# A change to a kernel

A Trainium2 kernel in Tile. Each change is traced through the code before it is run; then its result is given, and at the end why.

## The inputs

From the reference program:

~~~python
D_MODEL = 1024
BATCH = 1
SEQ = 256
DEPTH = 1
N_HEADS = 8
HEAD_DIM = 128
ATTN_WIDTH = N_HEADS * HEAD_DIM
ROPE_THETA = 10000.0
IDX_HEADS = 8
IDX_DIM = 64
IDX_TOPK_MAX = 256
Q_BLOCK = 32
SGU_GROUPS = 8
SGU_WIDTH = 1024
SGU_GROUP_DIM = SGU_WIDTH // SGU_GROUPS
CHUNK = 128
N_GROUPS = 4
EXPERTS_PER_GROUP = 8
N_EXPERTS = N_GROUPS * EXPERTS_PER_GROUP
TOP_K_INNER = 2
D_EXPERT = 256
NORM_EPS = 1e-6
SPLIT_SIZES = (ATTN_WIDTH, ATTN_WIDTH, ATTN_WIDTH,
               IDX_HEADS * IDX_DIM, IDX_DIM, IDX_HEADS,
               SGU_WIDTH, SGU_WIDTH,
               D_MODEL, D_MODEL)
D_IN_PROJ = sum(SPLIT_SIZES)
HEAD_DIM_2 = 64
A_HEADS = 4
B_HEADS = 4
C_HEADS = 8
C_KV_HEADS = 2
A_W = A_HEADS * HEAD_DIM_2
B_W = B_HEADS * HEAD_DIM_2
C_QW = C_HEADS * HEAD_DIM_2
C_KVW = C_KV_HEADS * HEAD_DIM_2
N_BRANCH = 3
IN_SIZES = (A_W, A_W, A_W, B_W, B_W, B_W, B_HEADS, C_QW, C_KVW, C_KVW, D_MODEL, D_MODEL, D_MODEL)
IN_COLS = sum(IN_SIZES)
MOBA_BLOCK = 256
def setup_inputs(seed=0):
    out = dict(first_inputs(seed))
    for name, value in second_inputs(seed + 1).items():
        if name != "x":
            out[name + "_2"] = value
    return out
def setup_inputs(seed=0):
    import zlib
    import numpy as np
    out = dict(_drawn_inputs(seed))
    spreads = {}
    factors = {'sgu_norm_g': 2.796,
     'b_router_group': 4.862,
     'b_router_expert': 3.831,
     'ln1_2': 2.712,
     'sinks_2': 5.041,
     'conv_b_2': 3.824,
     'ln2_2': 3.273}
    for name, (base, spread) in spreads.items():
        noise = np.random.default_rng([zlib.crc32(name.encode()), seed]).standard_normal(out[name].shape)
        drawn = base * np.exp(spread * noise) if base else spread * noise
        out[name] = __import__('jax').numpy.asarray(drawn.astype(out[name].dtype))
    for name, factor in factors.items():
        out[name] = (out[name] * factor).astype(out[name].dtype)
    return out
~~~

## The kernel

This version passes the check below. Parts that the changes do not touch are left out, as marked.

~~~python
import math
from contextlib import ExitStack, contextmanager
from collections import deque
import numpy as np
import concourse.bass as bass
import concourse.tile as tile
from concourse import mybir
from concourse.masks import make_identity
F32 = mybir.dt.float32
F32R = mybir.dt.float32r
BF16 = mybir.dt.bfloat16
I32 = mybir.dt.int32
U32 = mybir.dt.uint32
AF = mybir.ActivationFunctionType
OP = mybir.AluOpType
AX = mybir.AxisListType
P = 128
S = 256
NT = 2
D = 1024
KD = 8
# ... lines 22 to 26 left out
UNIT = 1024
class Ring:
    def __init__(self, nc):
        self.nc = nc
        self.units = []
        self.free = deque()
# ... lines 33 to 40 stand in the diff
            self.free.append((pool, tag, width, last))
        self.pump()
    def pump(self):
        while self.free and self.nload < len(self.units):
            slot = self.free.popleft()
            pool, tag, width, last = slot
# ... lines 47 to 58 left out
    def take(self):
        i = self.ntake
        self.ntake += 1
        return self.live[i][0], i
    def done(self, i):
        _, slot, left = self.live.pop(i)
        left[0] -= 1
        if left[0] == 0:
            self.free.append(slot)
            self.pump()
# ... lines 69 to 73 left out
def _build(ctx, tc, nc, a, out):
    consts = ctx.enter_context(tc.tile_pool(name="consts", bufs=1))
    psum = ctx.enter_context(tc.tile_pool(name="psum", bufs=1, space=bass.MemoryType.PSUM))
    dram = ctx.enter_context(tc.tile_pool(name="dram", bufs=1, space=bass.MemoryType.DRAM))
    big = ctx.enter_context(tc.tile_pool(name="big", bufs=1))
    def mm(shape, name="mm"):
        return psum.tile(shape, F32, name=name, tag="mm", bufs=4)
    def sm(shape, name="sm"):
        return psum.tile(shape, F32, name=name, tag="sm", bufs=4)
    def blk(n, shape, name, dt=F32):
        return big.tile(shape, dt, name=name, tag=f"B{n}", bufs=1)
    ring = Ring(nc)
    ring.add(a["u_in0"], 1024, 4)
    n_kiwi = 1
    ring.add(a["u_kw"], 576, 1)
    ring.add(a["u_in"], 1024, 56)
    ring.add(a["u_wa"], 1024, 8)
    ring.add(a["u_wb"], 1024, 8)
    ring.add(a["u_wout"], 1024, 8)
# ... lines 93 to 100 stand in the diff
    ring.add(a["u_mlp"], 1024, 66)
    turn = [0]
    def split(wt, n):
        w = turn[0] % 3
# ... lines 105 to 111 stand in the diff
        return wh, wl
    def dense_a(xh, xl, pss, k0, nk, kt, c0, n, stride):
        wt, i = ring.take()
        wh, wl = split(wt, nk * stride)
        ring.done(i)
        order = [(kk, t) for kk in range(nk) for t in range(NT)]
        if k0 + nk == kt:
            order = [(kk, t) for t in range(NT) for kk in range(nk)]
        for kk, t in order:
            k = k0 + kk
            rh = wh[:, kk * stride + c0:kk * stride + c0 + n]
            rl = wl[:, kk * stride + c0:kk * stride + c0 + n]
            lh = xh[:, k, t * P:(t + 1) * P]
            ll = xl[:, k, t * P:(t + 1) * P]
            nc.tensor.matmul(pss[t], lh, rh, start=(k == 0), stop=False)
            nc.tensor.matmul(pss[t], lh, rl, start=False, stop=False)
            nc.tensor.matmul(pss[t], ll, rh, start=False, stop=(k == kt - 1))
        return wh, wl
    def mat_b(ps, xh, xl, wh, wl, c, k, kt, first=True):
        nc.tensor.matmul(ps, wh[:, c:c + P], xh[:, k, :], start=(k == 0 and first), stop=False, skip_group_check=True)
        nc.tensor.matmul(ps, wh[:, c:c + P], xl[:, k, :], start=False, stop=False, skip_group_check=True)
        nc.tensor.matmul(ps, wl[:, c:c + P], xh[:, k, :], start=False, stop=(k == kt - 1), skip_group_check=True)
    def hilo(hi, lo, src):
        nc.scalar.activation(hi, src, AF.Copy)
        nc.vector.tensor_tensor(lo, src, hi.bitcast(F32), op=OP.subtract)
    def evac_scaled(dst, ps, sc, eng):
        if eng:
            nc.vector.tensor_scalar(dst, ps, sc, None, op0=OP.mult)
        else:
            nc.scalar.activation(dst, ps, AF.Copy, scale=sc)
    def rms_scale(dst, ss):
        n = ss.shape[-1]
        ms = consts.tile([P, n], F32, name="ms", tag=f"ms{n}", bufs=2)
        nc.vector.tensor_scalar(ms, ss, 1.0 / D, EPS, op0=OP.mult, op1=OP.add)
        nc.gpsimd.tensor_tensor(dst, ms, mhalf[:, :n], op=OP.pow)
    h = big.tile([P, NT, D], F32, name="h", tag="h", bufs=1)
    p3s = ExitStack()
    p3 = p3s.enter_context(tc.tile_pool(name="p3", bufs=1, side="right"))
    g1s = ExitStack()
    gap = g1s.enter_context(tc.tile_pool(name="gap1", bufs=1))
    def bcast(src, n):
        return bass.AP(tensor=src.tensor, offset=0, ap=[[0, P], [1, n]])
    warm = consts.tile([P, P], BF16, name="warm")
# ... lines 155 to 160 stand in the diff
    for i in range(4):
        nc.sync.dma_start(xn[:, 2 * i:2 * i + 2, :], a["xT"][:, 2 * i:2 * i + 2, :])
        if i < 3:
            ring.add_slots(big, [f"a{i}"])
    PPO = a["ppo"]
    RO = a["rowso"]
    rows = consts.tile([P, a["rows"].shape[1]], F32, name="rows")
# ... lines 168 to 170 left out
    def row(name):
        o, n = RO[name]
        return rows[:, o:o + n]
    posi = consts.tile([P, NT], I32, name="posi")
# ... lines 175 to 178 left out
    ident = consts.tile([P, P], F32, name="ident")
    make_identity(nc, ident)
    mhalf = consts.tile([P, 4], F32, name="mhalf")
    nc.vector.memset(mhalf, -0.5)
    halfpi = consts.tile([P, 1], F32, name="halfpi")
    nc.vector.memset(halfpi, math.pi / 2)
    def keep_warm(n):
# ... lines 186 to 203 stand in the diff
        t1 = p3.tile([P, 512], F32, name="rt1", tag="rt1", bufs=2)
        t2 = p3.tile([P, 512], F32, name="rt2", tag="rt2", bufs=2)
        w = n * d
        cv = cost[:, t, ::st]
        sv = sin2[:, t, :, ::st]
        nc.vector.tensor_tensor(t1[:, :w].rearrange("p (g d) -> p g d", d=half),
                                ps.rearrange("p (g d) -> p g d", d=half),
                                cv[:, None, :].to_broadcast([P, 2 * n, half]), op=OP.mult)
        p4 = ps.rearrange("p (h two d) -> p h two d", two=2, d=half)
        o4 = t2[:, :w].rearrange("p (h two d) -> p h two d", two=2, d=half)
        for j in range(2):
            nc.vector.tensor_tensor(o4[:, :, j, :], p4[:, :, 1 - j, :],
                                    sv[:, j, :][:, None, :].to_broadcast([P, n, half]), op=OP.mult)
        nc.vector.tensor_tensor(dst, t1[:, :w], t2[:, :w], op=OP.add)
        if dst2 is not None:
            nc.vector.tensor_tensor(dst2, t1[:, :w], t2[:, :w], op=OP.add)
    qiT = p3.tile([P, 4, S], F32, name="qiT")
    kiT = p3.tile([P, S], F32, name="kiT")
    wi = p3.tile([P, NT, 8], F32, name="wi")
    def proj_chunk():
        pss = [mm([P, 512]) for _ in range(NT)]
        for u in range(4):
            dense_a(xh, xl, pss, 2 * u, 2, KD, 0, 512, 512)
        return pss
    def transpose_into(dst, src, n, eng):
        pt = sm([P, 4, P])
        for j in range(n):
            nc.tensor.transpose(pt[:, j, :], src[:, j * P:(j + 1) * P], ident)
        if eng == "a":
# ... lines 233 to 239 stand in the diff
    rs1 = consts.tile([P, NT], F32, name="rs1")
    nc.vector.tensor_copy(ss[:, :NT], pss1)
    rms_scale(rs1, ss[:, :NT])
    inv = row("inv")
    posf = consts.tile([P, NT], F32, name="posf")
    nc.vector.tensor_copy(posf, posi)
    ang = p3.tile([P, NT, 64], F32, name="ang")
    nfl = p3.tile([P, NT, 64], F32, name="nfl")
    sint = p3.tile([P, NT, 64], F32, name="sint")
    cost = p3.tile([P, NT, 64], F32, name="cost")
    sin2 = p3.tile([P, NT, 2, 64], F32, name="sin2")
# ... lines 251 to 253 left out
    nc.vector.tensor_scalar(nfl, nfl, MAGIC, None, op0=OP.subtract)
# ... lines 255 to 259 left out
    nc.vector.tensor_scalar(ang, ang, 3.1415925, -3.1415925, op0=OP.min, op1=OP.max)
    nc.scalar.activation(sint, ang, AF.Sin)
    nc.scalar.activation(ang, ang, AF.Abs)
    nc.scalar.activation(cost, ang, AF.Sin, bias=halfpi, scale=-1.0)
    for t in range(NT):
        r = rs1[:, t:t + 1]
# ... lines 266 to 311 stand in the diff
        for h0 in range(0, 8, per):
            pscore = sm([P, per, nk])
            base = (h0 // (2 * per)) * 2 * per + (h0 // per) % 2
            hs = [base + 2 * j for j in range(per)]
            for j, hh in enumerate(hs):
                b0 = 64 * (hh % 2)
                nc.tensor.matmul(pscore[:, j, :], qiT[b0:b0 + 64, hh // 2, t * P:(t + 1) * P],
                                 kiT[b0:b0 + 64, :nk], start=True, stop=True)
            rel = p3.tile([P, 512], F32, name="rel", tag="rel", bufs=2)
            nc.scalar.activation(rel, pscore.rearrange("p a b -> p (a b)"), AF.Relu)
            for j, hh in enumerate(hs):
                rv = rel[:, j * nk:(j + 1) * nk]
                if hh == 0:
                    nc.vector.tensor_scalar(acc[:, :nk], rv, wi[:, t, 0:1], None, op0=OP.mult)
                else:
                    nc.vector.scalar_tensor_tensor(acc[:, :nk], rv, wi[:, t, hh:hh + 1], acc[:, :nk],
                                                   op0=OP.mult, op1=OP.add)
        wk = [p3.tile([P, S], F32, name=f"wk{i}", tag=f"wk{i}", bufs=1) for i in range(2)]
        nc.gpsimd.affine_select(out=wk[0][:, :nk], in_=acc[:, :nk], pattern=[[-1, nk]], compare_op=OP.is_ge,
                                fill=-BIG, base=t * P, channel_multiplier=1)
        for r in range(8):
            m8 = p3.tile([P, 8], F32, name="m8", tag="m8", bufs=2)
            nc.vector.max(out=m8, in_=wk[r % 2][:, :nk])
            nc.vector.match_replace(out=wk[(r + 1) % 2][:, :nk], in_to_replace=m8, in_values=wk[r % 2][:, :nk],
                                    imm_value=-2 * BIG)
        nc.vector.tensor_scalar(wk[1][:, :nk], wk[0][:, :nk], -1.5 * BIG, BIG, op0=OP.is_lt, op1=OP.mult)
# ... lines 338 to 347 stand in the diff
        lg = pool.tile([P, S], F32, name="lg", tag="lg", bufs=3)
        st = pool.tile([P, 4], F32, name="st", tag="st", bufs=6)
        nc.vector.tensor_tensor_reduce(lg[:, :nk], ps, bias_ap, -scale, init, OP.add, OP.min, st[:, 0:1])
        pr = pool.tile([P, S], F32, name="pr", tag="pr", bufs=3)
        nc.scalar.activation(pr[:, :nk], lg[:, :nk], AF.Exp, bias=st[:, 0:1], scale=-1.0, accum_out=st[:, 1:2])
        if sink is not None:
            nc.scalar.activation(st[:, 2:3], sink, AF.Exp, bias=st[:, 0:1])
            nc.vector.tensor_tensor(st[:, 1:2], st[:, 1:2], st[:, 2:3], op=OP.add)
        nc.vector.reciprocal(st[:, 3:4], st[:, 1:2])
# ... lines 357 to 392 stand in the diff
    ws = blk(0, [P, 2, D], "ws")
    wsT = ws[:, 0].rearrange("p (g s) -> p g s", g=8)
    sgug = ws[:, 1]
    nc.gpsimd.dma_start(wsT, a["wsT"])
    nc.gpsimd.dma_start(sgug, bcast(a["sgu_g"], D))
    nc.gpsimd.affine_select(out=wsT, in_=wsT, pattern=[[0, 8], [1, P]], compare_op=OP.is_ge, fill=0.0,
                            base=0, channel_multiplier=-1)
    ysh = blk(3, [P, 8, S], "ysh", F32R)
    ysl = blk(4, [P, 8, S], "ysl", F32R)
    bsg = ppv("sgu_b")
    def gating(t):
        bst = p2.tile([P, 2, 6], F32, name="bst", tag="bst", bufs=2)
        mv = p2.tile([P, 4], F32, name="mv", tag="mv", bufs=2)
        for c in range(2):
            nc.vector.bn_stats(out=bst[:, c, :], in_=sv[:, t, c * 512:(c + 1) * 512])
# ... lines 408 to 410 left out
        nc.vector.tensor_scalar(sv[:, t, :], sv[:, t, :], mv[:, 0:1], mv[:, 3:4], op0=OP.subtract, op1=OP.mult)
        nc.gpsimd.tensor_tensor(sv[:, t, :], sv[:, t, :], sgug, op=OP.mult)
        for c in range(2):
            pm = sm([P, 4, P])
            for g in range(4):
                gg = 4 * c + g
                nc.tensor.matmul(pm[:, g, :], wsT[:, gg, :], sv[:, t, gg * P:(gg + 1) * P], start=True, stop=True)
            for g in range(4):
                gg = 4 * c + g
                nc.vector.scalar_tensor_tensor(su[:, t, gg * P:(gg + 1) * P], pm[:, g, :], bsg[:, gg:gg + 1],
                                               su[:, t, gg * P:(gg + 1) * P], op0=OP.add, op1=OP.mult)
            pt = sm([P, 4, P])
            for g in range(4):
                gg = 4 * c + g
                nc.tensor.transpose(pt[:, g, :], su[:, t, gg * P:(gg + 1) * P], ident)
            hilo(ysh[:, 4 * c:4 * c + 4, t * P:(t + 1) * P], ysl[:, 4 * c:4 * c + 4, t * P:(t + 1) * P], pt)
    ga = gap.tile([P, NT, D], F32, name="ga")
    gb = gap.tile([P, NT, D], F32, name="gb")
    for i, dst in enumerate((ga, gb)):
        for c in range(2):
            pss = proj_chunk()
            for t in range(NT):
                nc.scalar.activation(dst[:, t, c * 512:(c + 1) * 512], pss[t], AF.Sigmoid, scale=rs1[:, t:t + 1])
# ... lines 434 to 436 left out
    for c in range(2):
        pss = [mm([P, 512]) for _ in range(NT)]
        for u in range(4):
            dense_a(ysh, ysl, pss, 2 * u, 2, KD, 0, 512, 512)
# ... lines 441 to 447 left out
    mTh = blk(1, [P, 8, S], "mTh", F32R)
    mTl = blk(2, [P, 8, S], "mTl", F32R)
    for c in range(2):
        pss = [mm([P, 512]) for _ in range(NT)]
        for u in range(4):
            dense_a(yTh, yTl, pss, 2 * u, 2, KD, 0, 512, 512)
        for t in range(NT):
# ... lines 455 to 457 left out
            pt = sm([P, 4, P])
# ... lines 459 to 480 left out
    def to_router(c):
        for k in range(4 * c, 4 * c + 4):
            pt = sm([P, NT, P])
# ... lines 484 to 496 left out
        pss = [mm([P, 512]) for _ in range(NT)]
# ... lines 498 to 601 left out
    m3 = m3s.enter_context(tc.tile_pool(name="m3", bufs=1, reuse_waits="tile"))
# ... lines 603 to 619 left out
    def beyond():
# ... lines 621 to 623 left out
        with tc.If(most > 32):
# ... lines 625 to 630 left out
            with tc.For_i(0, nw, 1):
                nc.vector.tensor_scalar(cgw, cgw, 32.0, None, op0=OP.subtract)
                for e in range(32):
# ... lines 634 to 646 left out
                    sl = m3.tile([32, 256], F32, name="sl", tag="sl", bufs=1)
                    gated_unit(sl, ph, rs)
                    pt = sm([P, 2, 32])
# ... lines 650 to 653 left out
                    for hf in range(2):
                        nc.sync.dma_start(w, a["u_exp"][24 * q + 16 + 4 * hf + j])
                        py = sm([32, 512])
# ... lines 657 to 664 left out
    def to_block2(c):
# ... lines 666 to 668 left out
        for k in range(4 * c, 4 * c + 4):
            if k % 2 == 0:
                pts = sm([P, 2, S])
            pt = pts[:, k % 2, :]
# ... lines 673 to 679 left out
    for q in range(8):
        if q == 7:
# ... lines 682 to 685 left out
            for k in range(0, KD, 4):
                for j in range(k, k + 4):
                    nc.vector.tensor_scalar(gfd[:, j, :], ident, ppv("gf")[:, j:j + 1], None, op0=OP.mult)
                pb = sm([P, 4, P])
# ... lines 690 to 713 left out
        sl = m3.tile([P, 256], F32, name="sl", tag="sl", bufs=1)
        gated_unit(sl, ph, rs)
        pt = sm([P, 2, P])
# ... lines 717 to 720 left out
        for hf in range(2):
            us = [ring.take() for _ in range(4)]
            py = sm([P, 512])
            for kk in range(2):
                for j in range(4):
                    nc.tensor.matmul(py[32 * j:32 * j + 32, :], at[:, kk, 32 * j:32 * j + 32],
                                     us[j][0][:, kk * 512:(kk + 1) * 512], start=(kk == 0), stop=(kk == 1),
                                     tile_position=(0, 32 * j))
            for _, i in us:
                ring.done(i)
            y = m3.tile([P, 512], F32, name="y", tag="y", bufs=1)
            if hf:
                nc.vector.tensor_scalar(y, py, gs, None, op0=OP.mult)
            else:
                nc.scalar.activation(y, py, AF.Copy, scale=gs)
            if q == 7 and hf == 1:
                uh = blk(1, [P, KD, S], "uh", F32R)
                ul = blk(2, [P, KD, S], "ul", F32R)
# ... lines 739 to 747 left out
    d1 = d1s.enter_context(tc.tile_pool(name="d1", bufs=1, side="right", reuse_waits="tile"))
# ... lines 749 to 751 left out
    cband = d1.tile([P, S], F32, name="cband")
    nc.vector.memset(cband, 0.0)
    nc.gpsimd.affine_select(out=cband, in_=cband, pattern=[[-1, S]], compare_op=OP.is_ge, fill=-BIG,
                            base=P, channel_multiplier=1)
    ssd = consts.tile([P, 2 * NT], F32, name="ssd")
    for t in range(NT):
        scr = blk(3 + t, [P, D], "scr")
        nc.scalar.activation(scr, h[:, t, :], AF.Square, accum_out=ssd[:, t:t + 1])
        nc.vector.tensor_tensor(x2[:, t, :], h[:, t, :], gfrow, op=OP.mult)
        scr = blk(3 + t, [P, D], "scr")
        nc.scalar.activation(scr, x2[:, t, :], AF.Square, accum_out=ssd[:, NT + t:NT + t + 1])
    ra = consts.tile([P, 3, NT], F32, name="ra")
# ... lines 764 to 768 left out
    rr = ra[:, 2, :]
    for t in range(NT):
        nc.vector.tensor_scalar(x2[:, t, :], x2[:, t, :], ra[:, 0, t:t + 1], None, op0=OP.mult)
    dg = d1.tile([P, S], F32, name="dg2")
    for t in range(NT):
        nc.vector.tensor_scalar(dg[:, t * P:(t + 1) * P], ident, rr[:, t:t + 1], None, op0=OP.mult)
    prb = sm([P, S])
    nc.tensor.matmul(prb, one2, dg, start=True, stop=True)
    rb = d1.tile([P, S], F32, name="rb")
    rbq = d1.tile([P, S], F32, name="rbq")
    nc.scalar.activation(rb, prb, AF.Copy)
# ... lines 780 to 793 stand in the diff
    qa, ka, qb, kb = (qk[:, i] for i in range(4))
    qcv = blk(5, [P, 2, 4, S], "qcv")
# ... lines 796 to 806 stand in the diff
        nc.gpsimd.dma_start(dst, bass.AP(tensor=drow.tensor, offset=drow.offset + h0 * 512,
                                         ap=[[1, P], [512, n], [1, S]]))
    pss = [mm([P, 512]) for _ in range(NT)]
    for u in range(4):
        dense_a(uh, ul, pss, 2 * u, 2, KD, 0, 512, 512)
    for t in range(NT):
        nc.scalar.activation(vab[:, t, :], pss[t], AF.Copy, scale=rr[:, t:t + 1])
    oh_ = blk(3, [P, 8, S], "oTh", F32R)
    ol_ = blk(4, [P, 8, S], "oTl", F32R)
# ... lines 816 to 827 stand in the diff
                pl = sm([P, nk])
                qt = t if extra else 1 - t
                nc.tensor.matmul(pl, qv[:, qt * P:(qt + 1) * P], kv[:, :nk], start=True, stop=extra is None)
                if extra is not None:
                    nc.tensor.matmul(pl, cx[64 * e:64 * e + 36, 4, t * P:(t + 1) * P],
                                     cx[64 * e:64 * e + 36, hh, :nk], start=False, stop=True)
                b = bias_of(hh)[:, (1 - t) * P:]
                if sink_of is None:
# ... lines 836 to 880 stand in the diff
    nc.scalar.activation(ee, az, AF.Exp)
    nc.vector.tensor_scalar(s_, ee, 2.0, None, op0=OP.add)
    nc.vector.reciprocal(s_, s_)
    nc.vector.tensor_tensor(s_, s_, ee, op=OP.mult)
    nc.vector.tensor_tensor(s2, s_, s_, op=OP.mult)
    nc.vector.tensor_scalar(po, s2, 1.0 / 17, 1.0 / 15, op0=OP.mult, op1=OP.add)
    for n in (13, 11, 9, 7, 5, 3, 1):
        nc.vector.tensor_tensor(po, po, s2, op=OP.mult)
        nc.vector.tensor_scalar(po, po, 1.0 / n, None, op0=OP.add)
    nc.vector.scalar_tensor_tensor(po, po, 2.0, s_, op0=OP.mult, op1=OP.mult)
    nc.vector.tensor_scalar(lm, fz, 0.0, None, op0=OP.min)
    lw = d1.tile([P, NT, 100], F32, name="lw")
    nc.vector.memset(lw, 0.0)
    for o in (0, 64):
        nc.vector.tensor_tensor(lw[:, :, o:o + 4], lm, po, op=OP.subtract)
        nc.vector.tensor_tensor(lw[:, :, o + 32:o + 36], po, lm, op=OP.subtract)
    tri = d1.tile([P, S], F32, name="tri")
    nc.vector.memset(tri, 1.0)
    nc.gpsimd.affine_select(out=tri[:, 0:P], in_=tri[:, 0:P], pattern=[[1, P]], compare_op=OP.is_ge, fill=0.0,
                            base=0, channel_multiplier=-1)
    pc = sm([100, S])
    nc.tensor.matmul(pc, lw[:, 0, :], tri, start=True, stop=False)
    nc.tensor.matmul(pc[:, P:], lw[:, 1, :], tri[:, 0:P], start=False, stop=True)
    sel = ppv("sel")[0:100]
# ... lines 905 to 919 stand in the diff
    for i in range(3):
        for c in range(2):
            pss = [mm([P, 512]) for _ in range(NT)]
            for u in range(4):
                dense_a(uh, ul, pss, 2 * u, 2, KD, 0, 512, 512)
            for t in range(NT):
                evac_scaled(gt[i][:, t, c * 512:(c + 1) * 512], pss[t], rr[:, t:t + 1], t)
# ... lines 927 to 930 left out
    ss3 = consts.tile([P, NT, 2], F32, name="ss3")
    mh2 = blk(1, [P, 8, S], "mh2", F32R)
    ml2 = blk(2, [P, 8, S], "ml2", F32R)
    for c in range(2):
        for i, (s0, nk) in enumerate(((0, 2), (2, 2), (4, 4))):
            pss = [mm([P, 512]) for _ in range(NT)]
            for u in range(nk // 2):
                dense_a(oh_[:, s0:s0 + nk, :], ol_[:, s0:s0 + nk, :], pss, 2 * u, 2, nk, 0, 512, 512)
# ... lines 939 to 944 left out
        for t in range(NT):
            pt = sm([P, 4, P])
            for j in range(4):
                nc.tensor.transpose(pt[:, j, :], gt[0][:, t, (4 * c + j) * P:(4 * c + j + 1) * P], ident)
            hilo(mh2[:, 4 * c:4 * c + 4, t * P:(t + 1) * P], ml2[:, 4 * c:4 * c + 4, t * P:(t + 1) * P], pt)
    e1s = ExitStack()
    e1 = e1s.enter_context(tc.tile_pool(name="e1", bufs=1, side="right"))
    lnf = e1.tile([P, D], F32, name="lnf")
    nc.gpsimd.dma_start(lnf, bcast(a["lnf"], D))
    one3 = e1.tile([P, P], F32, name="one3")
    nc.vector.memset(one3, 1.0)
    zh = blk(5, [P, KD, S], "zh", F32R)
    zl = blk(6, [P, KD, S], "zl", F32R)
    ln2 = ppv("ln2")
    for c in range(2):
        pss = [mm([P, 512]) for _ in range(NT)]
        for u in range(4):
            dense_a(mh2, ml2, pss, 2 * u, 2, KD, 0, 512, 512)
# ... lines 963 to 965 left out
        for k in range(4 * c, 4 * c + 4):
            if k % 2 == 0:
                pts = sm([P, 2, S])
            pt = pts[:, k % 2, :]
            for t in range(NT):
                nc.tensor.transpose(pt[:, t * P:(t + 1) * P], x2[:, t, k * P:(k + 1) * P], ident)
            nc.scalar.activation(zh[:, k, :], pt, AF.Copy, scale=ln2[:, k:k + 1])
            nc.vector.scalar_tensor_tensor(zl[:, k, :], pt, ln2[:, k:k + 1], zh[:, k, :].bitcast(F32),
                                           op0=OP.mult, op1=OP.subtract)
# ... lines 975 to 992 left out
    def up(j):
        pu = [sm([P, 2, S]) for _ in range(2)]
        for u in range(4):
            wt, i = ring.take()
            wh, wl = split(wt, 1024)
# ... lines 998 to 1020 left out
    def down(j, act):
        ah, al = act
        ws = []
        for hf in range(2):
            wt, i = ring.take()
# ... lines 1026 to 1029 left out
        for t, hf in order:
            wh, wl = ws[hf]
            for c0, c1 in ((0, 256), (256, 512)) if j == NJ - 1 and t * hf else ((0, 512),):
                ac = acc[t][hf][:, c0:c1]
                for kk in range(2):
                    lh = ah[:, kk, t * P:(t + 1) * P]
                    rh = wh[:, kk * 512 + c0:kk * 512 + c1]
# ... lines 1037 to 1092 left out
def layout(i):
# ... lines 1094 to 1100 left out
    q, k, v, qi, kw, su, sv, ga, gb = (w[:, s:e] for s, e in (
# ... lines 1102 to 1113 left out
    qc = w[:, 1540:2052].reshape(D, 2, 4, 64).transpose(0, 2, 1, 3).reshape(D, 512)
    vab = np.concatenate([w[:, 512:768], w[:, 1280:1536]], axis=1)
# ... lines 1116 to 1119 left out
    pa, pb, pc = (_units(f[n][0]).reshape(2, -1, P, 1024) for n in ("w_pa_2", "w_pb_2", "w_pc_2"))
# ... lines 1121 to 1132 left out
        for hh in range(4):
# ... lines 1134 to 1149 left out
    rparts = dict(inv=inv.astype(fl), iota=np.arange(32, dtype=fl), slot=slot.astype(fl),
                  br=np.concatenate([f["b_router_expert"][0], f["b_router_group"][0]]),
                  bf=f["b_f_2"][0], sinks=f["sinks_2"][0])
# ... lines 1153 to 1187 left out
~~~

## The check

Each version is built for the chip and then run in the instruction-level simulator with its race detector on. The run must end, and the outputs must be finite and agree with the reference within bounds. A version can fail by a data race, a semaphore race, a deadlock, NaN or inf, wrong values, a read of memory that it has not written, or a refusal by the build. The simulator fills memory that was never written with NaN and refuses most reads of bytes that still belong to an earlier tile. Tile gives a tile its slot at its first write; tiles of one tag take their slots in the order in which the code first writes them, while other ready work may be reordered; a deadlock over slots is found when the kernel is built.

## Change 1, to the kernel above

~~~diff
--- before.py
+++ after.py
@@ -33,8 +33,8 @@
         self.nload = 0
         self.ntake = 0
         self.live = {}
-    def add(self, dram, n, count):
-        for i in range(count):
+    def add(self, dram, n, count, first=0):
+        for i in range(first, first + count):
             self.units.append((dram[i], n))
     def add_slots(self, pool, tags, width=1, last=None):
         for tag in tags:
@@ -93,8 +93,9 @@
     moe0 = len(ring.units)
     ring.add(a["u_exp"], 1024, 192)
     moe1 = len(ring.units)
-    ring.add(a["u_c0"], 1024, 12)
+    ring.add(a["u_c0"], 1024, 8)
     ring.add(a["u_c3"], 520, 4)
+    ring.add(a["u_c0"], 1024, 4, 8)
     ring.add(a["u_c4"], 1024, 28)
     ring.add(a["u_p"], 1024, 8)
     ring.add(a["u_wo"], 1024, 8)
@@ -105,7 +106,7 @@
         turn[0] += 1
         wh = big.tile([P, UNIT], F32R, name="wh", tag=f"wh{w}", bufs=1)
         wl = big.tile([P, UNIT], F32R, name="wl", tag=f"wl{w}", bufs=1)
-        step = n if turn[0] > 1 else n // 2
+        step = n if turn[0] > 2 else n // 2
         for c in range(0, n, step):
             nc.scalar.activation(wh[:, c:c + step], wt[:, c:c + step], AF.Copy)
             nc.vector.tensor_tensor(wl[:, c:c + step], wt[:, c:c + step], wh[:, c:c + step].bitcast(F32), op=OP.subtract)
@@ -155,6 +156,8 @@
     nc.vector.memset(warm, 1.0)
     onec = consts.tile([P, 1], F32, name="onec")
     nc.vector.memset(onec, 1.0)
+    table = consts.tile([P, 1], F32, name="table")
+    nc.scalar.activation(table, onec, AF.Copy)
     pp = consts.tile([P, a["pp"].shape[1]], F32, name="pp")
     nc.scalar.dma_start(pp, a["pp"])
     xn = blk(0, [P, KD, S], "xn")
@@ -186,18 +189,16 @@
         junk = sm([P, P], name="junk")
         for _ in range(n):
             nc.tensor.matmul(junk, warm, warm, start=True, stop=True)
-    keep_warm(54)
+    keep_warm(50)
     xh = blk(1, [P, KD, S], "xh", F32R)
     xl = blk(2, [P, KD, S], "xl", F32R)
     g1 = ppv("g1")
     pss1 = sm([P, NT])
     sq = blk(5, [P, KD, S], "sq")
     for k in range(KD):
-        nc.scalar.activation(sq[:, k, :], xn[:, k, :], AF.Square)
-        if k:
-            nc.gpsimd.tensor_tensor(sq[:, 0, :], sq[:, 0, :], sq[:, k, :], op=OP.add)
-        nc.vector.tensor_scalar(xn[:, k, :], xn[:, k, :], g1[:, k:k + 1], None, op0=OP.mult)
-        hilo(xh[:, k, :], xl[:, k, :], xn[:, k, :])
+        nc.scalar.activation(xh[:, k, :], xn[:, k, :], AF.Copy, scale=g1[:, k:k + 1])
+        nc.vector.scalar_tensor_tensor(xl[:, k, :], xn[:, k, :], g1[:, k:k + 1], xh[:, k, :].bitcast(F32),
+                                       op0=OP.mult, op1=OP.subtract)
     def rope(dst, ps, n, d, t, dst2=None):
         half = d // 2
         st = 64 // half
@@ -233,7 +234,14 @@
             nc.scalar.activation(dst, pt[:, :n, :], AF.Copy)
         else:
             nc.vector.tensor_copy(dst, pt[:, :n, :])
-    pss = proj_chunk()
+    pss = [mm([P, 512]) for _ in range(NT)]
+    for u in range(4):
+        dense_a(xh, xl, pss, 2 * u, 2, KD, 0, 512, 512)
+        for k in (2 * u, 2 * u + 1):
+            nc.scalar.activation(sq[:, k, :], xn[:, k, :], AF.Square)
+            if k:
+                nc.gpsimd.tensor_tensor(sq[:, 0, :], sq[:, 0, :], sq[:, k, :], op=OP.add)
+            nc.vector.tensor_scalar(xn[:, k, :], xn[:, k, :], g1[:, k:k + 1], None, op0=OP.mult)
     for t in range(NT):
         nc.tensor.matmul(pss1[:, t:t + 1], sq[:, 0, t * P:(t + 1) * P], onec, start=True, stop=True)
     ss = consts.tile([P, 4], F32, name="ss")
@@ -266,46 +274,11 @@
         nc.vector.tensor_scalar(cost[:, t, :], cost[:, t, :], r, None, op0=OP.mult)
         nc.vector.tensor_scalar(sin2[:, t, 0, :], sint[:, t, :], r, -1.0, op0=OP.mult, op1=OP.mult)
         nc.vector.tensor_scalar(sin2[:, t, 1, :], sint[:, t, :], r, None, op0=OP.mult)
-    for t in range(NT):
-        qr = p3.tile([P, 512], F32, name="qr", tag="qr", bufs=2)
-        rope(qr, pss[t], 8, 64, t)
-        transpose_into(qiT[:, :, t * P:(t + 1) * P], qr, 4, "a")
-    wt, wi_i = ring.take()
-    pkw = sm([P, NT, 72])
-    for t in range(NT):
-        for k in range(KD):
-            nc.tensor.matmul(pkw[:, t, :], xn[:, k, t * P:(t + 1) * P], wt[:, k * 72:(k + 1) * 72],
-                             start=(k == 0), stop=(k == KD - 1))
-    ring.done(wi_i)
-    for t in range(NT):
-        kr = p3.tile([P, P], F32, name="kr", tag="kr", bufs=2)
-        rope(kr[:, :64], pkw[:, t, :64], 1, 64, t, dst2=kr[:, 64:])
-        nc.vector.tensor_scalar(wi[:, t, :], pkw[:, t, 64:72], rs1[:, t:t + 1], None, op0=OP.mult)
-        transpose_into(kiT[:, None, t * P:(t + 1) * P], kr, 1, "a")
-    t5s = blk(8, [32, 2, 512], "t5s")
-    ohc = t5s[:, 0, :]
-    mrow = t5s[0:12, 1, :]
-    nc.sync.dma_start(ohc, a["t5"])
-    tb = consts.tile([32, 12], F32, name="tb")
-    nc.sync.dma_start(tb, a["tbl"])
-    nc.sync.dma_start(mrow, a["t5m"])
-    pb = sm([12, 512])
-    nc.tensor.matmul(pb, tb, ohc, start=True, stop=True)
-    nc.vector.tensor_tensor(mrow, pb, mrow, op=OP.add)
-    drow = dram.tile([12, 512], F32, name="drow")
-    nc.gpsimd.dma_start(drow, mrow)
     qT = blk(3, [P, 8, S], "qT")
     kT = blk(4, [P, 8, S], "kT")
     v = blk(0, [P, NT, D], "v")
-    for dst in (qT, kT):
-        for c in range(2):
-            pss = proj_chunk()
-            for t in range(NT):
-                qr = p3.tile([P, 512], F32, name="qr", tag="qr", bufs=2)
-                rope(qr, pss[t], 4, 128, t)
-                transpose_into(dst[:, 4 * c:4 * c + 4, t * P:(t + 1) * P], qr, 4, "a")
     bias = [p3.tile([P, P * (t + 1)], F32, name=f"bias{t}") for t in range(NT)]
-    for t in range(NT):
+    def keep(t):
         nk = P * (t + 1)
         per = 512 // nk
         acc = p3.tile([P, S], F32, name="acc", tag="acc", bufs=1)
@@ -338,10 +311,60 @@
         nc.vector.tensor_scalar(wk[1][:, :nk], wk[1][:, :nk], BIG, None, op0=OP.subtract)
         nc.gpsimd.affine_select(out=bias[t], in_=wk[1][:, :nk], pattern=[[-1, nk]], compare_op=OP.is_ge,
                                 fill=-BIG, base=t * P, channel_multiplier=1)
-    for c in range(2):
-        pss = proj_chunk()
+    def index_rope():
+        for t in range(NT):
+            qr = p3.tile([P, 512], F32, name="qr", tag="qr", bufs=2)
+            rope(qr, psi[t], 8, 64, t)
+            transpose_into(qiT[:, :, t * P:(t + 1) * P], qr, 4, "a")
+        wt, wi_i = ring.take()
+        pkw = sm([P, NT, 72])
+        for t in range(NT):
+            for k in range(KD):
+                nc.tensor.matmul(pkw[:, t, :], xn[:, k, t * P:(t + 1) * P], wt[:, k * 72:(k + 1) * 72],
+                                 start=(k == 0), stop=(k == KD - 1))
+        ring.done(wi_i)
+        for t in range(NT):
+            kr = p3.tile([P, P], F32, name="kr", tag="kr", bufs=2)
+            rope(kr[:, :64], pkw[:, t, :64], 1, 64, t, dst2=kr[:, 64:])
+            nc.vector.tensor_scalar(wi[:, t, :], pkw[:, t, 64:72], rs1[:, t:t + 1], None, op0=OP.mult)
+            transpose_into(kiT[:, None, t * P:(t + 1) * P], kr, 1, "a")
+    def qk_rope(dst, c, pss):
+        for t in range(NT):
+            qr = p3.tile([P, 512], F32, name="qr", tag="qr", bufs=2)
+            rope(qr, pss[t], 4, 128, t)
+            transpose_into(dst[:, 4 * c:4 * c + 4, t * P:(t + 1) * P], qr, 4, "a")
+    def v_out(c, pss):
         for t in range(NT):
             nc.scalar.activation(v[:, t, c * 512:(c + 1) * 512], pss[t], AF.Copy, scale=rs1[:, t:t + 1])
+    psi = pss
+    late = index_rope
+    for name, c in (("q", 0), ("q", 1), ("k", 0), ("k", 1), ("v", 0), ("v", 1)):
+        pss = [mm([P, 512]) for _ in range(NT)]
+        for u in range(4):
+            dense_a(xh, xl, pss, 2 * u, 2, KD, 0, 512, 512)
+            if u == (1 if name + str(c) == "q0" else 1):
+                late()
+                if name + str(c) == "q1":
+                    keep(0)
+                elif name + str(c) == "v0":
+                    keep(1)
+        if name == "v":
+            late = lambda c=c, pss=pss: v_out(c, pss)
+        else:
+            late = lambda dst={"q": qT, "k": kT}[name], c=c, pss=pss: qk_rope(dst, c, pss)
+    late()
+    t5s = blk(8, [32, 2, 512], "t5s")
+    ohc = t5s[:, 0, :]
+    mrow = t5s[0:12, 1, :]
+    nc.sync.dma_start(ohc, a["t5"])
+    tb = consts.tile([32, 12], F32, name="tb")
+    nc.sync.dma_start(tb, a["tbl"])
+    nc.sync.dma_start(mrow, a["t5m"])
+    pb = sm([12, 512])
+    nc.tensor.matmul(pb, tb, ohc, start=True, stop=True)
+    nc.vector.tensor_tensor(mrow, pb, mrow, op=OP.add)
+    drow = dram.tile([12, 512], F32, name="drow")
+    nc.gpsimd.dma_start(drow, mrow)
     yTh = blk(5, [P, 8, S], "yTh", F32R)
     yTl = blk(6, [P, 8, S], "yTl", F32R)
     def softmax_t(pool, ps, bias_ap, nk, scale, init, sink=None):
@@ -357,36 +380,55 @@
         nc.vector.tensor_scalar(pr[:, :nk], pr[:, :nk], st[:, 3:4], None, op0=OP.mult)
         return pr
     FMAX = 3.0e38
-    for t in range(NT):
+    sv = blk(7, [P, NT, D], "sv")
+    todo = []
+    for c in range(2):
+        pss = [mm([P, 512]) for _ in range(NT)]
+        def unit(u, c=c, pss=pss):
+            dense_a(xh, xl, pss, 2 * u, 2, KD, 0, 512, 512)
+            if u == 3:
+                for t in range(NT):
+                    evac_scaled(sv[:, t, c * 512:(c + 1) * 512], pss[t], rs1[:, t:t + 1], t)
+        todo += [lambda u=u, f=unit: f(u) for u in range(4)]
+    groups = [(t, hp) for t in range(NT) for hp in range(0, 8, 2)]
+    def scores(t, hp):
         nk = P * (t + 1)
-        for h0 in range(0, 8, 4):
+        prs = []
+        for hh in (hp, hp + 1):
+            pl = sm([P, nk])
+            nc.tensor.matmul(pl, qT[:, hh, t * P:(t + 1) * P], kT[:, hh, :nk], start=True, stop=True)
+            prs.append(softmax_t(p3, pl, bias[t], nk, 128 ** -0.5, FMAX))
+        return prs
+    prs = scores(*groups[0])
+    for i, (t, hp) in enumerate(groups):
+        todo.pop(0)()
+        n = 2 * (t + 1)
+        pt = sm([P, 4, P])
+        for e in range(2):
+            for j in range(t + 1):
+                nc.tensor.transpose(pt[:, e * (t + 1) + j, :], prs[e][:, j * P:(j + 1) * P], ident)
+        pT = p3.tile([P, 4, P], F32, name="pT", tag="pT", bufs=2)
+        nc.scalar.activation(pT[:, :n, :], pt[:, :n, :], AF.Copy)
+        if i + 1 < len(groups):
+            prs = scores(*groups[i + 1])
+        h0 = hp // 4 * 4
+        if hp == h0:
             py = sm([P, 4, P], name="py")
-            for hp in range(h0, h0 + 4, 2):
-                pT = p3.tile([P, 4, P], F32, name="pT", tag="pT", bufs=2)
-                pt = sm([P, 4, P])
-                for hh in (hp, hp + 1):
-                    pl = sm([P, nk])
-                    nc.tensor.matmul(pl, qT[:, hh, t * P:(t + 1) * P], kT[:, hh, :nk], start=True, stop=True)
-                    pr = softmax_t(p3, pl, bias[t], nk, 128 ** -0.5, FMAX)
-                    for j in range(t + 1):
-                        nc.tensor.transpose(pt[:, (hh - hp) * (t + 1) + j, :], pr[:, j * P:(j + 1) * P], ident)
-                n = 2 * (t + 1)
-                nc.scalar.activation(pT[:, :n, :], pt[:, :n, :], AF.Copy)
-                for hh in (hp, hp + 1):
-                    for j in range(t + 1):
-                        nc.tensor.matmul(py[:, hh - h0, :], v[:, j, hh * P:(hh + 1) * P],
-                                         pT[:, (hh - hp) * (t + 1) + j, :], start=(j == 0), stop=(j == t))
+        for e in range(2):
+            hh = hp + e
+            for j in range(t + 1):
+                nc.tensor.matmul(py[:, hh - h0, :], v[:, j, hh * P:(hh + 1) * P], pT[:, e * (t + 1) + j, :],
+                                 start=(j == 0), stop=(j == t))
+        if hp != h0:
             hilo(yTh[:, h0:h0 + 4, t * P:(t + 1) * P], yTl[:, h0:h0 + 4, t * P:(t + 1) * P], py)
     p3s.close()
     p2s = ExitStack()
     p2 = p2s.enter_context(tc.tile_pool(name="p2", bufs=1, side="right"))
-    sv = blk(7, [P, NT, D], "sv")
     su = blk(8, [P, NT, D], "su")
-    for dst in (sv, su):
-        for c in range(2):
-            pss = proj_chunk()
-            for t in range(NT):
-                evac_scaled(dst[:, t, c * 512:(c + 1) * 512], pss[t], rs1[:, t:t + 1], t)
+    for c in range(2):
+        pss = proj_chunk()
+        for t in range(NT):
+            evac_scaled(su[:, t, c * 512:(c + 1) * 512], pss[t], rs1[:, t:t + 1], t)
     for dst in (sv, su):
         for t in range(NT):
             nc.scalar.activation(dst[:, t, :], dst[:, t, :], AF.Gelu_apprx_tanh)
@@ -780,14 +822,14 @@
     nc.scalar.activation(rbq, prb, AF.Copy, scale=0.125)
     def chunk_b(nblk, n, kt=KD, kper=2):
         pss = [mm([P, 2, S]) for _ in range((nblk + 1) // 2)]
-        for u in range(kt // kper):
+        def unit(u):
             wt, i = ring.take()
             wh, wl = split(wt, kper * n)
             ring.done(i)
             for kk in range(kper):
                 for b in range(nblk):
                     mat_b(pss[b // 2][:, b % 2, :], uh, ul, wh, wl, kk * n + b * P, u * kper + kk, kt, b % 2 == 0)
-        return pss
+        return pss, [lambda u=u: unit(u) for u in range(kt // kper)]
     def evac_b(dst, ps, r, back=False):
         nc.vector.tensor_tensor(dst[:, :, ::-1] if back else dst, ps, r[:, None, :].to_broadcast([P, 2, S]), op=OP.mult)
     qk = blk(0, [P, 4, 2, S], "qk")
@@ -796,11 +838,11 @@
     qc = qcv[:, 0]
     vab = qcv[:, 1].rearrange("p (t a) s -> p t (a s)", t=NT)
     kc = d1.tile([P, S], F32, name="kc")
-    def qk_chunk(dq, dk, back=False):
-        pss = chunk_b(4, 512)
-        evac_b(dq, pss[0], rbq, back)
-        evac_b(dk, pss[1], rb)
-    qk_chunk(qa, ka, True)
+    pss, todo = chunk_b(4, 512)
+    for f in todo:
+        f()
+    evac_b(qa, pss[0], rbq, True)
+    evac_b(ka, pss[1], rb)
     tb4 = d1.tile([P, 4, S], F32, name="tb4")
     tb8 = blk(8, [P, 8, S], "tb8")
     for dst, h0, n in ((tb4, 0, 4), (tb8, 4, 8)):
@@ -816,12 +858,12 @@
     sinks = row("sinks")
     nsink = consts.tile([P, 8], F32, name="nsink")
     nc.vector.tensor_scalar(nsink, sinks, -1.0, None, op0=OP.mult)
-    def heads2(t, slot0, nslots, qk, bias_of, v_of, extra=None, sink_of=None):
-        nk = P * (t + 1)
-        po_ = sm([P, nslots, P], name="po")
-        for sl in range(nslots):
-            pt = sm([P, 4, P])
-            pT = d1.tile([P, 4, P], F32, name="pT2", tag="pT2", bufs=2)
+    def attention(slot0, nslots, qk, bias_of, v_of, extra=None, sink_of=None, todo=()):
+        todo = list(todo)
+        groups = [(t, sl) for t in range(NT) for sl in range(nslots)]
+        def scores(t, sl):
+            nk = P * (t + 1)
+            prs = []
             for e in range(2):
                 hh = 2 * sl + e
                 qv, kv = qk(hh)
@@ -836,45 +878,50 @@
                     pr = softmax_t(d1, pl, b, nk, 1.0, FMAX)
                 else:
                     pr = softmax_t(d1, pl, b, nk, 1.0, nsink[:, hh:hh + 1], sink=sinks[:, hh:hh + 1])
+                prs.append(pr)
+            return prs
+        prs = scores(*groups[0])
+        for i, (t, sl) in enumerate(groups):
+            if todo:
+                todo.pop(0)()
+            n = 2 * (t + 1)
+            pt = sm([P, 4, P])
+            for e in range(2):
                 for j in range(t + 1):
-                    nc.tensor.transpose(pt[:, e * (t + 1) + j, :], pr[:, j * P:(j + 1) * P], ident)
-            n = 2 * (t + 1)
+                    nc.tensor.transpose(pt[:, e * (t + 1) + j, :], prs[e][:, j * P:(j + 1) * P], ident)
+            pT = d1.tile([P, 4, P], F32, name="pT2", tag="pT2", bufs=2)
             nc.scalar.activation(pT[:, :n, :], pt[:, :n, :], AF.Copy)
+            if i + 1 < len(groups):
+                prs = scores(*groups[i + 1])
+            if sl == 0:
+                po_ = sm([P, nslots, P], name="po")
             for e in range(2):
                 hh = 2 * sl + e
                 for j in range(t + 1):
                     nc.tensor.matmul(po_[64 * e:64 * e + 64, sl, :], v_of(hh, j), pT[:, e * (t + 1) + j, :],
                                      start=(j == 0), stop=(j == t))
-        hilo(oh_[:, slot0:slot0 + nslots, t * P:(t + 1) * P], ol_[:, slot0:slot0 + nslots, t * P:(t + 1) * P],
-             po_ if extra else po_[:, :, ::-1])
+            if sl == nslots - 1:
+                hilo(oh_[:, slot0:slot0 + nslots, t * P:(t + 1) * P], ol_[:, slot0:slot0 + nslots, t * P:(t + 1) * P],
+                     po_ if extra else po_[:, :, ::-1])
+        for f in todo:
+            f()
     def half(x, hh):
         return x[64 * (hh % 2):64 * (hh % 2) + 64, hh // 2, :]
-    for t in range(NT):
-        heads2(t, 0, 2, lambda hh: (half(qa, hh), half(ka, hh)), lambda hh: tb4[:, hh, :],
-               lambda hh, j: vab[:, j, 64 * hh:64 * hh + 64])
-    qk_chunk(qb, kb)
-    pk = mm([P, S])
-    pvf = [mm([P, 132]) for _ in range(NT)]
-    for u in range(4):
-        wt, i = ring.take()
-        wh, wl = split(wt, 520)
-        ring.done(i)
-        for kk in range(2):
-            k = 2 * u + kk
-            mat_b(pk, uh, ul, wh, wl, kk * 260, k, KD)
-            rh = wh[:, kk * 260 + 128:kk * 260 + 260]
-            rl = wl[:, kk * 260 + 128:kk * 260 + 260]
-            for t in range(NT):
-                lh = uh[:, k, t * P:(t + 1) * P]
-                nc.tensor.matmul(pvf[t], lh, rh, start=(k == 0), stop=False)
-                nc.tensor.matmul(pvf[t], lh, rl, start=False, stop=False)
-                nc.tensor.matmul(pvf[t], ul[:, k, t * P:(t + 1) * P], rh, start=False, stop=(k == KD - 1))
-    nc.vector.tensor_tensor(kc, pk, rb, op=OP.mult)
+    pkv = [mm([P, 260]) for _ in range(NT)]
+    attention(0, 2, lambda hh: (half(qa, hh), half(ka, hh)), lambda hh: tb4[:, hh, :],
+              lambda hh, j: vab[:, j, 64 * hh:64 * hh + 64],
+              todo=[lambda u=u: dense_a(uh, ul, pkv, 2 * u, 2, KD, 0, 260, 260) for u in range(4)])
+    kct = d1.tile([P, NT, P], F32, name="kct")
+    pt = sm([P, NT, P])
+    for t in range(NT):
+        nc.vector.tensor_scalar(kct[:, t, :], pkv[t][:, 0:128], rr[:, t:t + 1], None, op0=OP.mult)
+        nc.tensor.transpose(pt[:, t, :], kct[:, t, :], ident)
+    nc.scalar.activation(kc, pt.rearrange("p a b -> p (a b)"), AF.Copy)
     vc = d1.tile([P, NT, P], F32, name="vc")
     fz = d1.tile([P, NT, 4], F32, name="fz")
     for t in range(NT):
-        nc.scalar.activation(vc[:, t, :], pvf[t][:, 0:128], AF.Copy, scale=rr[:, t:t + 1])
-        nc.vector.scalar_tensor_tensor(fz[:, t, :], pvf[t][:, 128:132], rr[:, t:t + 1], row("bf"), op0=OP.mult, op1=OP.add)
+        nc.scalar.activation(vc[:, t, :], pkv[t][:, 128:256], AF.Copy, scale=rr[:, t:t + 1])
+        nc.vector.scalar_tensor_tensor(fz[:, t, :], pkv[t][:, 256:260], rr[:, t:t + 1], row("bf"), op0=OP.mult, op1=OP.add)
     lf = d1.tile([P, 6, NT, 4], F32, name="lf")
     az, ee, s_, s2, po, lm = (lf[:, i] for i in range(6))
     nc.vector.scalar_tensor_tensor(az, fz, -1.0, fz, op0=OP.mult, op1=OP.min)
@@ -905,15 +952,18 @@
     cx = d1.tile([100, 5, S], F32, name="cx")
     for i in range(5):
         nc.vector.tensor_scalar(cx[:, i, :], pc, sel[:, 2 * i:2 * i + 1], sel[:, 2 * i + 1:2 * i + 2], op0=OP.mult, op1=OP.add)
-    for t in range(NT):
-        heads2(t, 2, 2, lambda hh: (half(qb, hh), half(kb, hh)), lambda hh: cband,
-               lambda hh, j: vab[:, j, 256 + 64 * hh:256 + 64 * hh + 64], extra=True)
-    pss = chunk_b(4, 512)
+    pss, todo = chunk_b(4, 512)
+    for f in todo:
+        f()
+    evac_b(qb, pss[0], rbq)
+    evac_b(kb, pss[1], rb)
+    pss, todo = chunk_b(4, 512)
+    attention(2, 2, lambda hh: (half(qb, hh), half(kb, hh)), lambda hh: cband,
+              lambda hh, j: vab[:, j, 256 + 64 * hh:256 + 64 * hh + 64], extra=True, todo=todo)
     evac_b(qc[:, 0:2, :], pss[0], rbq, True)
     evac_b(qc[:, 2:4, :], pss[1], rbq, True)
-    for t in range(NT):
-        heads2(t, 4, 4, lambda hh: (qc[64 * (hh // 4):64 * (hh // 4) + 64, hh % 4, :], kc[64 * (hh // 4):64 * (hh // 4) + 64, :]),
-               lambda hh: tb8[:, hh, :], lambda hh, j: vc[:, j, 64 * (hh // 4):64 * (hh // 4) + 64], sink_of=True)
+    attention(4, 4, lambda hh: (qc[64 * (hh // 4):64 * (hh // 4) + 64, hh % 4, :], kc[64 * (hh // 4):64 * (hh // 4) + 64, :]),
+              lambda hh: tb8[:, hh, :], lambda hh, j: vc[:, j, 64 * (hh // 4):64 * (hh // 4) + 64], sink_of=True)
     d2s = ExitStack()
     d2 = d2s.enter_context(tc.tile_pool(name="d2", bufs=1))
     gt = [d2.tile([P, NT, D], F32, name=f"gt{i}") for i in range(2)] + [blk(7, [P, NT, D], "gt2")]
~~~

### Trace

1. The hunks, in order.
- `Ring.add` gains `first`, so a later slice of a DRAM array can be queued.
- The unit queue for the last block becomes `u_c0` 0..7, `u_c3` 0..3, `u_c0` 8..11, `u_c4`.
- `split` halves its work for the first two turns (tags wh0..2, wl0..2).
- `table` is a new [P,1] const, with one Copy on ScalarE.
- `keep_warm` issues 50 matmuls instead of 54. `xh`/`xl` (B1, B2) now come straight from `xn` and `g1`.
- The first projection chunk is written out, with squares (B5) and the scaling of `xn` (B0) inside.
- Rope, index, mask and v work becomes `keep` (called directly), `index_rope`, `qk_rope` and `v_out` (called through `late`) inside the chunk loop, with a last `late()` after the loop. The t5 work (B8) moves after it.
- The first attention is pipelined, with `sv` (B7) projection units between groups. The `su` projection remains afterwards.
- `chunk_b` returns closures. k/v of branch c, together with f, goes through `dense_a` with 260 columns, plus `kct` and a transpose.

2. New operands of the xh/xl hunk. `activation(xh, xn, Copy, scale=g1[:, k:k+1])` takes a [P,1] scale, and xl is computed as xn*g1 - xh on VectorE from SBUF. Is `xn` squared before it is scaled? For each k the code writes Square first, then `tensor_scalar(xn[:, k, :] ...)`. Tile tracks that write-after-read, and the xl read stands earlier still. The sum in `sq[:, 0, :]` is complete at k=7, before the `pss1` matmuls. This hunk keeps its values.

3. mm slots (4) under `late`. `psi` holds two and q0 takes two. At q0, u=1, `index_rope` reads `psi` and frees them. q1 then takes those two, and its u=1 frees q0's pair. At v1, v0's pair is freed at u=1, and the final `late()` frees v1's. No more than four are ever live. The lambdas bind `c` and `pss` by default argument, so rebinding the loop names does no harm.

4. Does the unit stream still match the takes? `take` is fully printed: `i = self.ntake; self.ntake += 1; return self.live[i][0], i`. It is strictly sequential. The queue at the start is
- `ring.add(a["u_in0"], 1024, 4)`: units 0..3,
- `ring.add(a["u_kw"], 576, 1)`: unit 4,
- `ring.add(a["u_in"], 1024, 56)`: units 5..60.
No hunk touches these three lines.

5. The takes before the change: `proj_chunk` takes 0..3, then `wt, wi_i = ring.take()` takes 4 and reads `wt[:, k * 72:(k + 1) * 72]`, k up to 7, so columns 0..575. That is exactly 576. Then q0 takes 5..8.

6. The takes after the change: the written-out chunk takes 0..3. Then the loop runs with name "q", c 0:
- u=0: `dense_a(xh, xl, pss, 0, 2, KD, 0, 512, 512)` takes unit 4, which is `u_kw`.
- u=1: takes unit 5, which is `u_in[0]`.
- `(1 if name + str(c) == "q0" else 1)` is 1 either way, so `late()` runs now: `index_rope` takes unit 6, `u_in[1]`, as its 72-column weights.
- u=2 and u=3: units 7 and 8, that is `u_in[2]`, `u_in[3]`.
From q1 on the positions agree again (9 onward), since the total is unchanged. The mismatch covers units 4, 5 and 6.

7. What does the u=0 trip read? `split(wt, nk * stride)` has n = 1024. It is the fifth split, so `turn[0]` is 5 and step is 1024. The two instructions read `wt[:, 0:1024]`. Unit 4 was queued with n = 576, so 448 columns (576..1023) are not covered by its load. The tile's shape and the load are in the unprinted lines 47 to 58 of `pump`. In a full-width tile those columns were never written for this tile, and they are either fresh bytes or bytes of an earlier unit in that slot. In a tile only as wide as n, the slice runs past it.

8. Could some other line reorder this? `n_kiwi = 1` is assigned and used in no printed line. `first` is passed only for `u_c0`. Nothing printed lets `take` pick another unit, so the mismatch stands.

9. The last block's stream: qa/ka takes `u_c0` 0..3, vab takes 4..7, the first `attention` takes four `u_c3` units with `nk * stride` = 520, equal to their n. Then qb/kb takes `u_c0` 8..11 and qc takes `u_c4` 0..3. This part of the reorder matches.

10. `pkv` is [P,260] fp32, 1040 bytes, inside one bank. Columns 0:128 are k, 128:256 v, 256:260 f, as the old `kk * 260 + 128` split had it. `kct` scales per token by `rr` and the transpose gives [feature, token], equal to the old `pk * rb`.

11. sm slots in `attention`: the live set at worst is `po_`, `pt` and two `pl`, which is four. While `po_` is held, `pt` is freed by its copy into `pT`, and each `pl` is freed by its own softmax. With nslots = 4, `start` on a later slot clears `has_written` bits of that bank and its quadrants. By the Trainium skill's PSUM page it clears bits only, and the earlier slots' sums are complete. The first attention has the same count with `py`. `pr` has 3 buffers: two are read by transposes that precede the next `scores`. No cycle shows.

12. B0: `v` is first written by `v_out`, at v1's u=1, after the `pkw` matmuls read `xn`. B5: `sq` is last read by `pss1`, before `yTh`. B7: `sv` moves earlier. Whether the ring also uses that tag then is in left-out lines and is not decided here.

13. Weighing. The certain fault on every schedule is the unit order. It is met first in q0's u=0 `split`, which reads 1024 columns of a unit loaded with 576. That read of unwritten or stale bytes comes before any wrong product from swapped weights reaches an output. If `pump` makes the tile exactly n wide, a refusal at the build is possible. If the missing columns happened to be filled, wrong values would follow. The forecast is a read of memory that was not written for that tile.

Verdict before the run: it reads memory that it has not written, or goes out of bounds (chance of passing: 3 in 100).

### Result

The version read memory that it had not written, or went out of bounds.

~~~text
RuntimeError: Attempt to read data for sbuf tensor a4_99 (id: 18) accessed memory that's partially uninitialized
~~~

## Trying a fix

Step 6's order and step 7's 448 columns without a load explain the partially uninitialized read. `a4_99` is likely unit 4's tile in ring slot `a4`; 99 and id 18 only identify it. A repair must queue `u_kw` as unit 6, matching the delayed take.

~~~diff
--- before.py
+++ after.py
@@ -86,6 +86,7 @@
     ring.add(a["u_in0"], 1024, 4)
     n_kiwi = 1
+    ring.add(a["u_in"], 1024, 2)
     ring.add(a["u_kw"], 576, 1)
-    ring.add(a["u_in"], 1024, 56)
+    ring.add(a["u_in"], 1024, 54, 2)
     ring.add(a["u_wa"], 1024, 8)
     ring.add(a["u_wb"], 1024, 8)
~~~

Units 4 and 5 become `u_in[0]` and `u_in[1]`, unit 6 is `u_kw`, and units 7 to 60 are `u_in[2]` to `u_in[55]`. All 56 remain in order, and later indices and the total stay the same. The remaining risk is a fault that the early stop hid, chiefly the earlier `sv` in B7 against left-out ring slots, or a slot cycle in the pipelined attention. Passing is likely. Chance of passing: 87 in 100.

The patched version passed the check.

The run confirms that the new queue order passes the whole check in the simulator; the patched version was not run on a chip. The patch cures the fault and gives up no part of the change. The cause's "must queue `u_kw` as unit 6" holds only while the take of `u_kw` stays in the `late()` call at u=1; with that take elsewhere, for example before the loop, the entry must stand at the matching place in the queue. That `a4_99` is unit 4's tile rests on left-out lines, as its "likely" says.

## Why change 1 failed

The deciding rule is the code's own: `i = self.ntake` hands units out strictly in queue order, so the takes must follow the queue in order and in width.

Before the change, the `ring.take()` for `u_kw` came directly after the first chunk's four takes, and that placement protected the read.

A chip would be harmed (not run). By the code, q0 would multiply by `u_kw` data and stale columns, and `index_rope` would use `u_in[1]` as its weights.

The trace in hindsight. The forecast before the run was right, by the right cause. Steps 6 and 7 decided it, and they hold.

Step 7 left the tile width open because lines of `pump` are unprinted. The message points to a tile wide enough for the slice and partly unwritten, neither an earlier tile's bytes nor a bounds fault. Step 12 left B7 against the ring's tags open. The patched version keeps that `sv` placement and passed in the simulator. No second fault showed.

To carry over. When a take from a strictly ordered weight ring is deferred into a closure or moved past other takes, list queue entries and takes side by side, with each entry's loaded width against the width its consumer reads.
